# Shared-key and second query-half projections computed already transposed, with new block semaphores and a reordered layer-1 schedule

A Trainium2 kernel in raw Bass, reviewed for correctness before it was run.

## The reference

~~~python
import math
import jax, jax.numpy as jnp
from jax import lax
import numpy as np
D_MODEL = 1024
BATCH = 1
SEQ = 256
DEPTH = 2
N_HEADS = 8
HEAD_DIM = D_MODEL // N_HEADS
ROT_DIM = HEAD_DIM // 4
ROPE_THETA = 500000.0
D_FF = ((8 * D_MODEL // 3 + 255) // 256) * 256
MOBA_BLOCK = 256
MOBA_TOPK = 3
MOBA_Q_CHUNK = 64
SB_Q_BLOCK = 128
N_A_LAYERS = DEPTH // 2
N_B_LAYERS = DEPTH - N_A_LAYERS
DEEPNORM_ALPHA = (2.0 * DEPTH) ** 0.25
DEEPNORM_BETA = (8.0 * DEPTH) ** -0.25
LN_EPS = 1e-5
N_SUB = 3
NEG_INF = -1e30
kernel_name = 'yoco_moba_stickbreak_macaron_deepnorm_adaln'
def layer_norm(x, g, b):
    xf = x.astype(jnp.float32)
    mu = jnp.mean(xf, axis=-1, keepdims=True)
    var = jnp.mean(jnp.square(xf - mu), axis=-1, keepdims=True)
    return ((xf - mu) * lax.rsqrt(var + LN_EPS) * g.astype(jnp.float32) + b.astype(jnp.float32)).astype(x.dtype)
def modulate(x, shift, scale):
    return x * (1.0 + scale[:, None, :]) + shift[:, None, :]
def post_norm_residual(x, y, gate, weight, g, b):
    return layer_norm(DEEPNORM_ALPHA * x + weight * (1.0 + gate[:, None, :]) * y, g, b)
def swiglu(h, w_in, w_out):
    g, u = jnp.split(h @ w_in, 2, axis=-1)
    return (jax.nn.silu(g) * u) @ w_out
def split_heads(t):
    b, s, _ = t.shape
    return t.reshape(b, s, N_HEADS, HEAD_DIM).transpose(0, 2, 1, 3)
def merge_heads(t):
    b, h, s, d = t.shape
    return t.transpose(0, 2, 1, 3).reshape(b, s, h * d)
def partial_rotary(t, pos):
    half = ROT_DIM // 2
    inv_freq = jnp.power(ROPE_THETA, -jnp.arange(half, dtype=jnp.float32) * 2.0 / ROT_DIM)
    ang = pos.astype(jnp.float32)[:, None] * inv_freq[None, :]
    cos = jnp.cos(ang)[None, None]
    sin = jnp.sin(ang)[None, None]
    tr = t[..., :ROT_DIM].astype(jnp.float32)
    t1, t2 = tr[..., :half], tr[..., half:]
    rot = jnp.concatenate([t1 * cos - t2 * sin, t2 * cos + t1 * sin], axis=-1).astype(t.dtype)
    return jnp.concatenate([rot, t[..., ROT_DIM:]], axis=-1)
def _moba_one_sequence(q_b, kb_b, vb_b, idx_b, k_own_b, v_own_b, own_mask, scale):
    h, qc, n_sel = idx_b.shape
    heads = jnp.arange(h)[:, None, None]
    kg = kb_b[heads, idx_b]
    vg = vb_b[heads, idx_b]
    s_sel = jnp.einsum('hqd,hqjkd->hqjk', q_b, kg).reshape(h, qc, -1).astype(jnp.float32) * scale
    s_own = jnp.einsum('hqd,hkd->hqk', q_b, k_own_b).astype(jnp.float32) * scale
    s_own = jnp.where(own_mask[None], s_own, NEG_INF)
    p = jax.nn.softmax(jnp.concatenate([s_sel, s_own], axis=-1), axis=-1).astype(vg.dtype)
    n_k = n_sel * MOBA_BLOCK
    p_sel = p[..., :n_k].reshape(h, qc, n_sel, MOBA_BLOCK)
    p_own = p[..., n_k:]
    return (jnp.einsum('hqjk,hqjkd->hqd', p_sel, vg)
            + jnp.einsum('hqk,hkd->hqd', p_own, v_own_b))
def moba_attention(q, k, v):
    b, h, s, dh = q.shape
    scale = dh ** -0.5
    n_full = s // MOBA_BLOCK
    kbar = k[:, :, :n_full * MOBA_BLOCK].reshape(b, h, n_full, MOBA_BLOCK, dh).astype(jnp.float32).mean(axis=3)
    outs = []
    for t0 in range(0, s, MOBA_Q_CHUNK):
        cur = t0 // MOBA_BLOCK
        own_lo = cur * MOBA_BLOCK
        own_hi = min(own_lo + MOBA_BLOCK, s)
        q_c = q[:, :, t0:t0 + MOBA_Q_CHUNK]
        k_own = k[:, :, own_lo:own_hi]
        v_own = v[:, :, own_lo:own_hi]
        own_mask = (own_lo + jnp.arange(own_hi - own_lo))[None, :] <= (t0 + jnp.arange(MOBA_Q_CHUNK))[:, None]
        n_sel = min(MOBA_TOPK, cur)
        if n_sel == 0:
            sc = jnp.einsum('bhqd,bhkd->bhqk', q_c, k_own).astype(jnp.float32) * scale
            p = jax.nn.softmax(jnp.where(own_mask[None, None], sc, NEG_INF), axis=-1).astype(v.dtype)
            outs.append(jnp.einsum('bhqk,bhkd->bhqd', p, v_own))
        else:
            gate = jnp.einsum('bhqd,bhnd->bhqn', q_c.astype(jnp.float32), kbar[:, :, :cur])
            _, idx = lax.top_k(gate, n_sel)
            kb = k[:, :, :cur * MOBA_BLOCK].reshape(b, h, cur, MOBA_BLOCK, dh)
            vb = v[:, :, :cur * MOBA_BLOCK].reshape(b, h, cur, MOBA_BLOCK, dh)
            o = lax.map(lambda a: _moba_one_sequence(a[0], a[1], a[2], a[3], a[4], a[5], own_mask, scale),
                        (q_c, kb, vb, idx, k_own, v_own))
            outs.append(o)
    return jnp.concatenate(outs, axis=2)
def stick_breaking_attention(q, k, v):
    b, h, s, dh = q.shape
    scale = dh ** -0.5
    outs = []
    for t0 in range(0, s, SB_Q_BLOCK):
        t1 = t0 + SB_Q_BLOCK
        z = jnp.einsum('bhqd,bhkd->bhqk', q[:, :, t0:t1], k[:, :, :t1]).astype(jnp.float32) * scale
        strict = jnp.arange(t1)[None, :] < (t0 + jnp.arange(SB_Q_BLOCK))[:, None]
        log_keep = jnp.where(strict, jax.nn.log_sigmoid(-z), 0.0)
        log_after = lax.cumsum(log_keep, axis=3, reverse=True) - log_keep
        w = jnp.where(strict, jnp.exp(jax.nn.log_sigmoid(z) + log_after), 0.0)
        outs.append(jnp.einsum('bhqk,bhkd->bhqd', w.astype(v.dtype), v[:, :, :t1]))
    return jnp.concatenate(outs, axis=2)
def setup_inputs(seed: int = 0) -> dict:
    key = jax.random.key(seed)
    ks = jax.random.split(key, 14)
    d, f = D_MODEL, D_FF
    nrm = jax.random.normal
    return {
        'x': nrm(ks[0], (BATCH, SEQ, d), jnp.float32),
        'c': nrm(ks[1], (BATCH, d), jnp.float32),
        'w_ada': nrm(ks[2], (DEPTH, d, 3 * N_SUB * d), jnp.float32) * (0.1 * d ** -0.5),
        'b_ada': nrm(ks[3], (DEPTH, 3 * N_SUB * d), jnp.float32) * 0.01,
        'ln_g': 1.0 + 0.02 * nrm(ks[4], (DEPTH, N_SUB, d), jnp.float32),
        'ln_b': 0.02 * nrm(ks[5], (DEPTH, N_SUB, d), jnp.float32),
        'w_ffn_in': nrm(ks[6], (DEPTH, 2, d, 2 * f), jnp.float32) * d ** -0.5,
        'w_ffn_out': nrm(ks[7], (DEPTH, 2, f, d), jnp.float32) * (f ** -0.5 * DEEPNORM_BETA),
        'w_qkv_a': nrm(ks[8], (N_A_LAYERS, d, 3 * d), jnp.float32) * d ** -0.5,
        'w_q_b': nrm(ks[9], (N_B_LAYERS, d, d), jnp.float32) * d ** -0.5,
        'w_kv_ada': nrm(ks[10], (d, 2 * d), jnp.float32) * (0.1 * d ** -0.5),
        'b_kv_ada': nrm(ks[11], (2 * d,), jnp.float32) * 0.01,
        'w_kv_b': nrm(ks[12], (d, 2 * d), jnp.float32) * d ** -0.5,
        'w_o': nrm(ks[13], (DEPTH, d, d), jnp.float32) * (d ** -0.5 * DEEPNORM_BETA),
    }
def reference(x, c, w_ada, b_ada, ln_g, ln_b, w_ffn_in, w_ffn_out, w_qkv_a, w_q_b,
              w_kv_ada, b_kv_ada, w_kv_b, w_o):
    b, s, d = x.shape
    pos = jnp.arange(s)
    cond = jax.nn.silu(c)
    k_sh = None
    v_sh = None
    for l in range(DEPTH):
        if l == N_A_LAYERS:
            kv_mod = (cond @ w_kv_ada + b_kv_ada).reshape(b, 2, d)
            kv = modulate(x, kv_mod[:, 0], kv_mod[:, 1]) @ w_kv_b
            k_sh, v_sh = jnp.split(kv, 2, axis=-1)
            k_sh = split_heads(k_sh)
            v_sh = split_heads(v_sh)
        mod = (cond @ w_ada[l] + b_ada[l]).reshape(b, 3 * N_SUB, d)
        h = modulate(x, mod[:, 0], mod[:, 1])
        x = post_norm_residual(x, swiglu(h, w_ffn_in[l, 0], w_ffn_out[l, 0]), mod[:, 2], 0.5, ln_g[l, 0], ln_b[l, 0])
        h = modulate(x, mod[:, 3], mod[:, 4])
        if l < N_A_LAYERS:
            q, k, v = jnp.split(h @ w_qkv_a[l], 3, axis=-1)
            q = partial_rotary(split_heads(q), pos)
            k = partial_rotary(split_heads(k), pos)
            y = moba_attention(q, k, split_heads(v))
        else:
            q = split_heads(h @ w_q_b[l - N_A_LAYERS])
            y = stick_breaking_attention(q, k_sh, v_sh)
        y = merge_heads(y) @ w_o[l]
        x = post_norm_residual(x, y, mod[:, 5], 1.0, ln_g[l, 1], ln_b[l, 1])
        h = modulate(x, mod[:, 6], mod[:, 7])
        x = post_norm_residual(x, swiglu(h, w_ffn_in[l, 1], w_ffn_out[l, 1]), mod[:, 8], 0.5, ln_g[l, 2], ln_b[l, 2])
    return x
_drawn_inputs = setup_inputs
def setup_inputs(seed=0):
    import zlib
    import numpy as np
    out = dict(_drawn_inputs(seed))
    spreads = {}
    factors = {'b_ada': 8.0, 'b_kv_ada': 8.0}
    for name, (base, spread) in spreads.items():
        noise = np.random.default_rng([zlib.crc32(name.encode()), seed]).standard_normal(out[name].shape)
        drawn = base * np.exp(spread * noise) if base else spread * noise
        out[name] = __import__('jax').numpy.asarray(drawn.astype(out[name].dtype))
    for name, factor in factors.items():
        out[name] = (out[name] * factor).astype(out[name].dtype)
    return out
~~~

## The kernel before

This version passed the check below.

Parts that the change does not touch are left out, as marked.

~~~python
from contextlib import ExitStack
import numpy as np
import concourse.bass as bass
from concourse import mybir
F32 = mybir.dt.float32
F32R = mybir.dt.float32r
BF16 = mybir.dt.bfloat16
ACT = mybir.ActivationFunctionType
ALU = mybir.AluOpType
AX = mybir.AxisListType
P = 128
D = 1024
SEQ = 256
KT = D // P
TT = SEQ // P
HEADS = 8
DH = D // HEADS
ROT = DH // 4
DFF = 2816
STEPS = DFF // 256
DEPTH = 2
ALPHA = (2.0 * DEPTH) ** 0.25
EPS = 1e-5
SCALE = DH ** -0.5
CH = 2048
RAW = 5
STAGED = 8
SPL = 5
MODS = 9
LOG_EXP = "natural_log_exp_and_others"
FFN_CHUNKS = 3 * STEPS
N_FFN = [0] * 4
N_FFN[0] = 0
N_QKV = N_FFN[0] + FFN_CHUNKS
N_WO = [N_QKV + 12, 0]
N_FFN[1] = N_WO[0] + 4
N_KV = N_FFN[1] + FFN_CHUNKS
N_FFN[2] = N_KV + 8
N_Q = N_FFN[2] + FFN_CHUNKS
N_WO[1] = N_Q + 4
N_FFN[3] = N_WO[1] + 4
N_ALL = N_FFN[3] + FFN_CHUNKS
KV = 2
ORDER = [(0, 0), (0, 1), (0, 3), (0, 4), (0, 6), (0, 7), (0, 2), (0, 5),
         (KV, 0), (KV, 1), (1, 0), (1, 1), (0, 8),
         (1, 3), (1, 4), (1, 6), (1, 7), (1, 2), (1, 5), (1, 8)]
UNITS = len(ORDER)
BIAS_AT = [{0: 0, KV: MODS, 1: MODS + 2}[layer] + j for layer, j in ORDER]
def unit(layer, j):
    return ORDER.index((layer, j))
H_OF = [(unit(0, 0), unit(0, 1), None),
# ... lines 52 to 57 left out
GATE_OF = [unit(0, 2), unit(0, 5), unit(0, 8), unit(1, 2), unit(1, 5), unit(1, 8)]
def kept(u):
    return sum(v not in GATE_OF for v in range(2, u + 1))
FIRST_UNIT = [unit(0, 3), unit(KV, 0), unit(1, 3), None]
START_PRODUCTS = (44, 40, 8)
MORE_STEPS = 1
GATE_W = [0.5, 1.0, 0.5, 0.5, 1.0, 0.5]
C_ID, C_TRI, C_CAUSAL, C_STRICT, C_KEEP, C_COS, C_SIN = (
    0, 128, 256, 384, 512, 640, 704)
C_ALL = 768
NORM_OF_FFN = [0, 2, 3, 5]
LAST_CHUNK = [N_FFN[0] + FFN_CHUNKS - 1, N_WO[0] + 3, N_FFN[1] + FFN_CHUNKS - 1,
              N_FFN[2] + FFN_CHUNKS - 1, N_WO[1] + 3, N_FFN[3] + FFN_CHUNKS - 1]
H_OF_FFN = [0, 2, 4, 6]
H_AFTER_NORM = [1, 2, 3, 5, 6]
IN_PAIR = [[N_FFN[f] + (3 * s - 1 if s else 0) for s in range(STEPS)] for f in range(4)]
IN_PAIR[0][1] = 1
QKV_PAIRS = [N_QKV + 2 * i for i in range(6)]
KV_PAIRS = [N_KV + 2 * i for i in range(4)]
Q_PAIRS = [N_Q + 2 * i for i in range(2)]
PAIRS = IN_PAIR[0] + QKV_PAIRS + IN_PAIR[1] + KV_PAIRS + IN_PAIR[2] + Q_PAIRS + IN_PAIR[3]
PROJECTIONS = QKV_PAIRS + KV_PAIRS + Q_PAIRS
TURNED = QKV_PAIRS[:4] + KV_PAIRS[1:3] + Q_PAIRS
def tile_count(pairs, n, t):
    return 2 * pairs.index(n) + t + 1
def half_of(n, half):
    return n + (2 if n < 2 else 1) * half
def out_chunk(f, s):
    return N_FFN[f] + (3 * s + 4 if s < STEPS - 1 else FFN_CHUNKS - 1)
USE_ORDER = []
for _f in range(4):
    for _s in range(STEPS):
        if _f == 0 and _s < 2:
            USE_ORDER += [2 * _s, 2 * _s + 1]
        else:
            USE_ORDER += [IN_PAIR[_f][_s], IN_PAIR[_f][_s] + 1]
        if 1 <= _s <= STEPS - 3:
            USE_ORDER.append(out_chunk(_f, _s - 1))
    USE_ORDER += [out_chunk(_f, STEPS - 3 + i) for i in range(3)]
    USE_ORDER += [list(range(N_QKV, N_FFN[1])), list(range(N_KV, N_FFN[2])), list(range(N_Q, N_FFN[3])), []][_f]
def used(n):
    return USE_ORDER.index(n) + 1
def split_places():
    holders, found = [None] * SPL, []
# ... lines 102 to 106 left out
SPLIT = split_places()
# ... lines 108 to 116 left out
ROW_AT = row_places()
FREED_BY = {unit(KV, 0): 1, unit(1, 3): 2, unit(1, 8): 4}
def build(nc, x, c, w_ada, b_ada, ln_g, ln_b, w_ffn_in, w_ffn_out, w_qkv_a, w_q_b,
          w_kv_ada, b_kv_ada, w_kv_b, w_o, consts, out):
    ctx = ExitStack()
    with ctx:
        def sb(name, shape, dt=F32):
            return ctx.enter_context(nc.sbuf_tensor(name, shape, dt))
        def sem(name):
            return ctx.enter_context(nc.semaphore(name))
# ... lines 127 to 187 left out
        psum = ctx.enter_context(nc.psum_tensor("psum", [P, 8, 512], F32))
# ... lines 189 to 217 left out
        turned = sem("turned")
        h_act = sem("h_act")
        h_dve = sem("h_dve")
        h_hi_ready = sem("h_hi_ready")
        h_lo_ready = sem("h_lo_ready")
        coef_ready = sem("coef_ready")
        silu_ready = sem("silu_ready")
        a_ready = sem("a_ready")
        a_hi_ready = sem("a_hi_ready")
        a_lo_ready = sem("a_lo_ready")
        gate_ready = sem("gate_ready")
        first_tile = sem("first_tile")
        a_turned = sem("a_turned")
        tile_kept = sem("tile_kept")
        tile_turned = sem("tile_turned")
        head_kept = sem("head_kept")
        y_ready = sem("y_ready")
        dve_step = sem("dve_step")
        mean_ready = sem("mean_ready")
        sq_ready = sem("sq_ready")
        sd_ready = sem("sd_ready")
        xn_ready = sem("xn_ready")
        centre_done = sem("centre_done")
        x_scaled_done = sem("x_scaled_done")
        x_ready = sem("x_ready")
        out_done = sem("out_done")
        rope_done = sem("rope_done")
        score_ready = sem("score_ready")
        nmax_ready = sem("nmax_ready")
        exp_done = sem("exp_done")
        prob_ready = sem("prob_ready")
# ... lines 249 to 282 left out
        def slot_of(n):
            return raw[:, n % RAW, :]
        def hi_of(n):
            return w_hi[:, SPLIT[n][0], :]
        def lo_of(n):
            return w_lo[:, SPLIT[n][0], :]
        @block.sync
        def _(sp):
            def load(n, parts):
                if n >= RAW:
                    sp.wait_ge(w_lo_ready, n - RAW + 1)
                elif n >= 1:
                    sp.wait_ge(acc_steps, 2 * (n + 2) + 2)
                for dst, src in parts:
                    sp.dma_start(dst, src).then_inc(raw_in[n % RAW], 16)
            def load_ffn(f):
                w_in, w_out = w_ffn_in[f // 2, f % 2], w_ffn_out[f // 2, f % 2]
# ... lines 300 to 357 left out
        def _(pool):
            def load_unit(u):
# ... lines 360 to 369 left out
                for row in range(8):
                    place, _, free = ROW_AT[u, row]
                    pool.wait_ge(acc_steps, free if free else MORE_STEPS + 16)
                    if row == 2 and u in FREED_BY:
                        pool.wait_ge(x_scaled_done, 2 * FREED_BY[u] + 2)
                    pool.dma_start(ada_rows[place], ada_view(w)[:, row, j * D:(j + 1) * D])\
                        .then_inc(ada_in[place], 16)
# ... lines 377 to 413 left out
        def wait_tile(engine, n, t):
            if t == 0:
                engine.wait_ge(first_tile, PAIRS.index(n) + 1)
            else:
                engine.wait_ge(w_used, used(half_of(n, 1)))
        @block.scalar
        def _(act):
            def split_hi(n):
                act.wait_ge(raw_in[n % RAW], 32 * (n // RAW + 1))
                if SPLIT[n][1] is not None:
                    act.wait_ge(w_used, used(SPLIT[n][1]))
                nc.scalar.activation(hi_of(n), slot_of(n), ACT.Copy).then_inc(w_hi_ready, 1)
            def silu(f, s, t):
                wait_tile(act, IN_PAIR[f][s], t)
                if (f, s) == (0, 1):
                    act.wait_ge(a_ready, step_count(0, 0, t))
                nc.scalar.activation(silu_t[t], step_bank(f, s, t)[:, 0:256], ACT.Silu).then_inc(silu_ready, 1)
            def inner_hi(f, s, t):
                act.wait_ge(a_turned, step_count(f, s, t))
                nc.scalar.activation(inner_part(s, t, 0), inner_bank(f, s, t), ACT.Copy).then_inc(a_hi_ready, 1)
            def ffn(f):
                first_unit, n = FIRST_UNIT[f], N_FFN[f]
# ... lines 436 to 479 left out
                nc.scalar.preload_act_table(ACT.Sqrt)
            def keep_unit(u, tiles=KT):
                act.wait_ge(unit_out, u - 1)
                for k in range(tiles):
# ... lines 484 to 487 left out
            def gate_hi(i, last_use):
                act.wait_ge(w_used, used(last_use))
                act.wait_ge(acc_steps, MORE_STEPS + 8 * GATE_OF[i] + 8)
                nc.scalar.activation(sums_hi, acc[:, :], ACT.Copy).then_inc(sums_hi_ready, 1)
            def load_ln_rows(i):
                if i:
# ... lines 494 to 507 left out
            def h_hi(i, t, pair):
                act.wait_ge(h_dve if pair % 2 else h_act, modulated(i, t, pair // 2))
                nc.scalar.activation(hT_hi[:, 2 * pair:2 * pair + 2, t * P:(t + 1) * P],
                                     h_fulls[t][:, 2 * pair:2 * pair + 2, :], ACT.Copy).then_inc(h_hi_ready, 1)
            def h_half(i, t, half):
                h_pair(i, t, half)
# ... lines 514 to 518 left out
            def deviation(i, t):
# ... lines 520 to 522 left out
                act.wait_ge(sq_ready, 2 * i + t + 1)
                nc.scalar.activation(sd[:, t:t + 1], sq[:, t:t + 1], ACT.Sqrt, scale=1.0 / D, bias=eps_t[:, 0:1])\
                  .then_inc(sd_ready, 1)
            def norm(i, table, ahead):
                h = H_AFTER_NORM[i]
                deviation(i, 0)
                h_tile(h, 0)
                split_hi(ahead)
                deviation(i, 1)
                if table is LOG_EXP:
                    nc.scalar.preload_act_table_set(LOG_EXP)
                else:
                    nc.scalar.preload_act_table(table)
                h_tile(h, 1)
            def keep_yT(layer, h):
                act.wait_ge(pv_ready, HEADS * layer + h + 1)
                nc.scalar.activation(yT_part(h, 0), value_bank(layer, h), ACT.Copy).then_inc(yT_hi_ready, 1)
            def keep_values(n, t, group):
                wait_tile(act, n, t)
                nc.scalar.activation(v_sb[:, t, 512 * group:512 * group + 512], gu[t], ACT.Copy).then_inc(tile_kept, 1)
            def keep_tile(n, t):
                wait_tile(act, n, t)
                nc.scalar.activation(q_tok[t], gu[t], ACT.Copy).then_inc(tile_kept, 1)
            def keep_heads(n, t, side, group, scale=1.0):
                act.wait_ge(tile_turned, tile_count(TURNED, n, t))
                nc.scalar.activation(side[:, 4 * group:4 * group + 4, t * P:(t + 1) * P],
                                     misc[t].rearrange("p (g t) -> p g t", g=4), ACT.Copy, scale=scale)\
                  .then_inc(head_kept, 1)
            nc.scalar.preload_act_table(ACT.Silu)
            act.wait_ge(set_up, 1)
            nc.scalar.activation(neg_ones_r[:, :], neg_ones[:, :], ACT.Copy)
            for r, w in enumerate((ln_g, ln_b)):
                act.dma_start(tmp[0:48, r * P:(r + 1) * P], w.rearrange("l s (k p) -> (l s k) p", p=P))\
                   .then_inc(rows_in, 16)
            for block_, row, b, first, rows in ((0, 0, b_ada[0], 0, 72), (0, 72, b_kv_ada, 0, 8),
                                                (1, 0, b_kv_ada, 8, 8), (1, 8, b_ada[1], 0, 72)):
# ... lines 559 to 563 left out
            act.wait_ge(rows_turned, 1)
            nc.scalar.activation(rowsT[:, :], misc[1][:, 0:256], ACT.Copy).then_inc(rows_ready, 1)
            for half in range(2):
                for t in range(TT):
# ... lines 568 to 584 left out
            def keep_probT(h):
                act.wait_ge(probT_ready, h + 1)
                nc.scalar.activation(qT[:, h, :], y[2 + h % 2][:, 0:SEQ], ACT.Copy)
                nc.scalar.activation(kT[:, h, 0:P], y[2 + h % 2][:, SEQ:384], ACT.Copy).then_inc(probT_kept, 1)
            keep_tile(q0, 0)
            split_hi(n + 3)
            keep_tile(q0, 1)
            act.wait_ge(x_scaled_done, 1)
            keep_heads(q0, 0, qT, 0)
            split_hi(n + 4)
# ... lines 595 to 604 left out
            keep_tile(q1, 1)
            act.wait_ge(x_scaled_done, 2)
            keep_heads(q1, 0, qT, 1)
            soft_exp(0)
# ... lines 609 to 642 left out
            keep_yT(0, 3)
            gate_hi(1, QKV_PAIRS[5])
            split_hi(N_WO[0] + 3)
            keep_yT(0, 4)
            keep_yT(0, 5)
            split_hi(N_WO[0] + 4)
            split_hi(N_WO[0] + 5)
            keep_gate(1)
            keep_yT(0, 6)
            keep_yT(0, 7)
            nc.scalar.preload_act_table(ACT.Sqrt)
            norm(1, ACT.Silu, N_FFN[1] + 2)
            ffn(1)
            norm(2, ACT.Silu, N_KV + 2)
            n = N_KV
            v0, k0, k1, v1 = KV_PAIRS
            keep_values(v0, 0, 0)
            split_hi(n + 3)
            keep_values(v0, 1, 0)
            split_hi(n + 4)
            split_hi(n + 5)
            keep_tile(k0, 0)
            split_hi(n + 6)
            keep_tile(k0, 1)
            keep_heads(k0, 0, kT, 0)
            split_hi(n + 7)
            keep_tile(k1, 0)
            keep_heads(k0, 1, kT, 0)
            split_hi(n + 8)
            keep_tile(k1, 1)
            keep_heads(k1, 0, kT, 1)
            h_pair(4, 1, 0)
            h_pair(4, 1, 1)
            split_hi(n + 9)
            keep_values(v1, 0, 1)
            keep_heads(k1, 1, kT, 1)
            h_tile(4, 0)
            keep_values(v1, 1, 1)
            for pair in range(4):
                h_hi(4, 1, pair)
            ffn(2)
            norm(3, LOG_EXP, N_Q + 2)
            n = N_Q
            q0, q1 = Q_PAIRS
            def stick_logs(h):
                act.wait_ge(z_ready, h + 1)
                if h >= 4:
                    act.wait_ge(pv_ready, HEADS + h - 3)
                nc.scalar.activation(stick[:, h % 4, :], y[h % 4][:, 0:384], ACT.Abs).then_inc(abs_done, 1)
                act.wait_ge(abs_done, h + 1)
                nc.scalar.activation(stick[:, h % 4, :], stick[:, h % 4, :], ACT.Exp, scale=-1.0).then_inc(expn_done, 1)
                act.wait_ge(expn_done, h + 1)
                nc.scalar.activation(stick[:, h % 4, :], stick[:, h % 4, :], ACT.Ln, bias=1.0).then_inc(ln1p_done, 1)
            def stick_weights(h):
                act.wait_ge(stick_ready, h + 1)
                nc.scalar.activation(stick[:, h % 4, :], y[h % 4][:, 0:384], ACT.Exp).then_inc(weight_ready, 1)
            keep_tile(q0, 0)
            split_hi(n + 3)
            keep_tile(q0, 1)
            split_hi(N_WO[1])
            act.wait_ge(x_scaled_done, 2 * 3 + 1)
            keep_heads(q0, 0, qT, 0, SCALE)
            keep_heads(q0, 1, qT, 0, SCALE)
            split_hi(N_WO[1] + 1)
            keep_tile(q1, 0)
            stick_logs(0)
            stick_logs(1)
            act.wait_ge(x_scaled_done, 2 * 3 + 2)
            keep_heads(q1, 0, qT, 1, SCALE)
            split_hi(N_WO[1] + 2)
            keep_tile(q1, 1)
            for h in range(2, HEADS + 3):
                if h < HEADS:
                    stick_logs(h)
                if h <= HEADS + 1:
                    stick_weights(h - 2)
                if h == 2:
                    keep_heads(q1, 1, qT, 1, SCALE)
                if h >= 3:
                    keep_yT(1, h - 3)
                if h == 6:
                    load_ln_rows(4)
                if h == HEADS + 1:
                    split_hi(N_WO[1] + 3)
            gate_hi(4, Q_PAIRS[1])
            split_hi(N_WO[1] + 4)
            split_hi(N_WO[1] + 5)
            keep_gate(4)
            nc.scalar.preload_act_table(ACT.Sqrt)
            norm(4, ACT.Silu, N_FFN[3] + 2)
            ffn(3)
            deviation(5, 0)
            deviation(5, 1)
        @block.vector
        def _(dve):
# ... lines 738 to 742 left out
            def split_lo(n):
                dve.wait_ge(w_hi_ready, n + 1)
                nc.vector.tensor_tensor(lo_of(n), slot_of(n), hi_of(n).bitcast(F32), ALU.subtract)\
                  .then_inc(w_lo_ready, 1)
            def start_rows(m):
                sums = acc0 if m < 4 else acc[:, :]
                dve.wait_ge(staged_in[m], 16)
                for r in range(2):
                    factor, src = cond[:, 2 * (m % 4) + r:2 * (m % 4) + r + 1], staged(m)[:, r, :]
                    if m % 4 == 0 and r == 0:
                        nc.vector.tensor_scalar(sums, src, factor, None, ALU.mult).then_inc(acc_steps, 1)
                        continue
                    dve.wait_ge(acc_steps, 2 * m + r)
# ... lines 756 to 765 left out
            def accumulate(u, q, rows=(0, 1)):
# ... lines 767 to 771 left out
                for r in rows:
# ... lines 773 to 776 left out
                    if q == 0 and r == 0:
                        if u not in GATE_OF:
                            nc.vector.tensor_scalar(acc[:, :], part, factor, None, ALU.mult)\
                              .then_inc(acc_steps, 1)
                            continue
                        dve.wait_ge(bias_in, 16 * GATE_OF.index(u) + 16)
                        base = gate[:, :]
                    else:
# ... lines 785 to 798 left out
            def coefficients(i):
                shift, scale, norm_i = H_OF[i]
                dve.wait_ge(mod_ready, kept(scale))
                a, b = coef[:, i, 0, :], coef[:, i, 1, :]
                both = modT[:, shift:scale + 1, :]
                own(nc.vector.tensor_tensor(both, both, biasT[:, BIAS_AT[shift]:BIAS_AT[scale] + 1, :], ALU.add))
                if norm_i is None:
                    nc.vector.tensor_copy(b, modT[:, shift, :])
                    nc.vector.tensor_scalar_add(a, modT[:, scale, :], 1.0).then_inc(coef_ready, 1)
                    return
                g_t = lnT[:, 0, norm_i * KT:(norm_i + 1) * KT]
# ... lines 810 to 820 left out
            def inner_lo(f, s, t):
                dve.wait_ge(a_hi_ready, step_count(f, s, t))
                nc.vector.tensor_tensor(inner_part(s, t, 1), inner_bank(f, s, t), inner_part(s, t, 0).bitcast(F32),
                                        ALU.subtract).then_inc(a_lo_ready, 1)
            def ffn(f, operands, norm_before=None):
                n, i, first_unit = N_FFN[f], NORM_OF_FFN[f], FIRST_UNIT[f]
                def quarter(s, t):
# ... lines 828 to 903 left out
            def residual(i, t, half):
                if (t, half) == (1, 1):
                    dve.wait_ge(w_used, used(LAST_CHUNK[i]))
                else:
                    dve.wait_ge(y_ready, 3 * i + 2 * t + half + 1)
# ... lines 909 to 923 left out
            def x_scaled(i, t):
                dve.wait_ge(ln_row_in, 32 * (i + 1))
                dve.wait_ge(xn_ready, 4 * i + 2 * t + 2)
                nc.vector.tensor_tensor(x_sb[:, t, :], z[:, t, :], g_row[:, :], ALU.mult).then_inc(x_scaled_done, 1)
            def x_shifted(i, t):
                dve.wait_ge(x_scaled_done, 2 * i + t + 1)
                nc.vector.tensor_tensor(x_sb[:, t, :], x_sb[:, t, :], b_row[:, :], ALU.add).then_inc(x_ready, 1)
            def norm(i):
# ... lines 932 to 999 left out
            def rope(pair, t):
                dve.wait_ge(tile_kept, tile_count(PROJECTIONS, pair, t))
                to = q_tok[t].rearrange("p (g d) -> p g d", g=4)
                x_rot = to[:, :, 0:ROT]
# ... lines 1004 to 1006 left out
                if count > 2:
                    dve.wait_ge(rope_done, count - 2)
                nc.vector.tensor_tensor(rope_cos[t], x_rot, cos_t[t].unsqueeze(1).to_broadcast(wide), ALU.mult)
                own(nc.vector.tensor_tensor(rope_sin[t], x_rot, sin_t[t].unsqueeze(1).to_broadcast(wide), ALU.mult))
# ... lines 1011 to 1013 left out
            def soft_max(h):
                dve.wait_ge(score_ready, h + 1)
                nc.vector.reduce_max(mx[:, h, 0:1], y[h % 2][:, 0:P], AX.X)
                own(nc.vector.reduce_max(mx[:, h, 1:2], y[h % 2][:, P:384], AX.X))
                nc.vector.tensor_scalar(nmx[:, h, :], mx[:, h, :], -SCALE, None, ALU.mult).then_inc(nmax_ready, 1)
            def soft_scale(h):
                dve.wait_ge(exp_done, h + 1)
# ... lines 1021 to 1091 left out
            split_lo(n + 2)
            split_lo(n + 3)
            x_scaled(2, 0)
            x_scaled(2, 1)
            split_lo(n + 4)
            x_shifted(2, 0)
            split_lo(n + 5)
            x_shifted(2, 1)
            split_lo(n + 6)
            coefficients(4)
            split_lo(n + 7)
            split_lo(n + 8)
            for half in range(2):
                h_pair(4, 1, half)
            split_lo(n + 9)
            dve.wait_ge(tile_turned, 12)
            h_tile(4, 0)
            for pair in range(4):
                h_lo(4, 1, pair)
            ffn(2, (5,))
            norm(3)
            n, gate_unit = N_Q, GATE_OF[4]
            split_lo(n + 2)
            accumulate(gate_unit, 0)
            split_lo(n + 3)
            x_scaled(3, 0)
            x_scaled(3, 1)
            split_lo(N_WO[1])
            def stick_sums(h):
                dve.wait_ge(ln1p_done, h + 1)
                if h >= 2:
# ... lines 1123 to 1125 left out
                nc.vector.tensor_tensor(sp_t[:, h % 2, 0:P], sp_t[:, h % 2, 0:P], keep, ALU.mult)
                nc.vector.tensor_tensor(sp_t[:, h % 2, SEQ:384], sp_t[:, h % 2, SEQ:384], keep, ALU.mult)\
                  .then_inc(keepsum_ready, 1)
            for h in range(HEADS + 3):
# ... lines 1130 to 1152 left out
        def _(pe):
            def three(dst, stat, mov, start, stop):
                (s_hi, s_lo), (m_hi, m_lo) = stat, mov
                nc.tensor.matmul(dst, s_hi, m_hi, start=start, stop=False)
# ... lines 1157 to 1189 left out
            def stay_busy(times):
                for _ in range(times):
                    nc.tensor.matmul(gu[0][:, 0:256], zeros[:, 0:P], zeros[:, :], start=True, stop=True)
            def wide(n, t, h=None, between=(None, None)):
                at_k, other = between
                for k in range(KT):
                    if k == at_k:
                        other()
                    if k % 4 == 0:
                        pe.wait_ge(w_lo_ready, n + k // 4 + 1)
                    if k % 2 == 0:
                        if h is not None:
                            pe.wait_ge(h_lo_ready, split_count(h, t, k // 2))
                    last = three(gu[t], h_tok(k, t), w_half(n, k), k == 0, k == KT - 1)
                    if t == 1 and k % 4 == 3:
                        last.then_inc(w_used, 1)
                if t == 0:
                    last.then_inc(first_tile, 1)
            def half_tile(s, t, half):
                n = IN_PAIR[0][s]
                pe.wait_ge(w_lo_ready, half_of(n, half) + 1)
                for k in range(4 * half, 4 * half + 4):
                    if k % 2 == 0:
                        pe.wait_ge(h_lo_ready, split_count(0, t, k // 2))
                    last = three(step_bank(0, s, t), h_tok(k, t), w_half(n, k), k == 0, k == KT - 1)
                if t == 1:
                    last.then_inc(w_used, 1)
                elif half == 1:
                    last.then_inc(first_tile, 1)
            def sum_start(sums, dst, tiles, first=False):
                for k in tiles:
                    last = nc.tensor.matmul(dst[:, k:k + 1], sums[:, k * P:(k + 1) * P], one[:, :],
                                            start=first and k == tiles[0], stop=True, skip_group_check=True)
                return last
            def add_rows(n, operand, t, halves=(0, 1), first=False, last=False):
# ... lines 1225 to 1231 left out
                return end
            def last_rows(chunks, operands, ready, i, between=None):
                for half in range(2):
                    for c in (1, 2):
                        if half == 0:
                            pe.wait_ge(w_lo_ready, chunks[c] + 1)
                            ready(c, 0)
                        end = add_rows(chunks[c], operands[c], 0, (half,), last=c == 2)
# ... lines 1240 to 1248 left out
                for c in range(3):
                    add_rows(chunks[c], operands[c], 1, (1,), last=c == 2).then_inc(w_used, 1)
            def lead(n, i):
                wide(n, 0, H_AFTER_NORM[i], between=(6, lambda: turn_normed(i, 1)))
# ... lines 1253 to 1259 left out
            def inner_done(f, s, t):
                pe.wait_ge(a_lo_ready, step_count(f, s, t))
            def ffn(f, norm_before=None):
                first_unit, h, pairs = FIRST_UNIT[f], H_OF_FFN[f], IN_PAIR[f]
                if f == 0:
# ... lines 1265 to 1271 left out
                    o = out_chunk(f, 0)
                    pe.wait_ge(w_lo_ready, o + 1)
                    inner_done(f, 0, 0)
                    add_rows(o, inner(0), 0, first=True)
                    inner_done(f, 0, 1)
                    add_rows(o, inner(0), 1, first=True).then_inc(w_used, 1)
                else:
                    if norm_before is None:
# ... lines 1280 to 1282 left out
                    if f == 2:
                        pe.wait_ge(tile_kept, tile_count(PROJECTIONS, KV_PAIRS[3], 1))
                    wide(pairs[0], 1, h)
                    turn_inner(f, 0, 0)
                for s in range(2 if f == 0 else 1, STEPS):
# ... lines 1288 to 1305 left out
                    o = out_chunk(f, s - 1)
                    pe.wait_ge(w_lo_ready, o + 1)
                    add_rows(o, inner(s - 1), 0, first=s == 1)
                    if s == STEPS - 2:
                        continue
                    inner_done(f, s - 1, 1)
                    add_rows(o, inner(s - 1), 1, first=s == 1).then_inc(w_used, 1)
                i = NORM_OF_FFN[f]
                inner_done(f, STEPS - 2, 1)
                spread_gate(i)
                steps = [STEPS - 3 + c for c in range(3)]
                last_rows([out_chunk(f, s) for s in steps], [inner(s) for s in steps],
                          lambda c, t: inner_done(f, STEPS - 3 + c, t), i,
                          between=lambda: turn_inner(f, STEPS - 1, 1))
            def turn_tile(n, t):
                count = tile_count(TURNED, n, t)
                if n in QKV_PAIRS:
                    pe.wait_ge(rope_done, count)
                else:
                    pe.wait_ge(tile_kept, tile_count(PROJECTIONS, n, t))
                if count > 2:
                    pe.wait_ge(head_kept, count - 2)
                for g in range(4):
                    last = nc.tensor.transpose(misc[t][:, g * P:(g + 1) * P], q_tok[t][:, g * P:(g + 1) * P], ident)
                last.then_inc(tile_turned, 1)
            def project(n, t, between=(None, None)):
                pe.wait_ge(tile_kept, 2 * PROJECTIONS.index(n) - 2 + t + 1)
                wide(n, t, between=between)
            def weigh_values(layer, h, first, second):
                if layer == 0:
                    pe.wait_ge(probT_kept, h + 1)
                if h >= 2:
                    pe.wait_ge(yT_lo_ready, HEADS * layer + h - 1)
                dst = value_bank(layer, h)
                nc.tensor.matmul(dst, v_sb[:, 0, h * DH:(h + 1) * DH], first, start=True, stop=False)
                nc.tensor.matmul(dst[:, P:SEQ], v_sb[:, 1, h * DH:(h + 1) * DH], second, start=False, stop=True)\
                  .then_inc(pv_ready, 1)
            def heads_pair(j):
                return lambda jj, t: tuple(yT_part(2 * j + jj, low)[:, t * P:(t + 1) * P] for low in range(2))
            def output_rows(layer, j, tiles=(0, 1), halves=(0, 1)):
                pe.wait_ge(yT_lo_ready, HEADS * layer + 2 * j + 2)
                pe.wait_ge(w_lo_ready, N_WO[layer] + j + 1)
                for t in tiles:
                    end = add_rows(N_WO[layer] + j, heads_pair(j), t, halves, first=j == 0)
                if t == 1:
                    end.then_inc(w_used, 1)
            def output_end(layer, between=None):
                last_rows([N_WO[layer] + j for j in (1, 2, 3)], [heads_pair(j) for j in (1, 2, 3)],
                          lambda c, t: pe.wait_ge(yT_lo_ready, HEADS * layer + 4 + 2 * c), 3 * layer + 1, between)
            pe.wait_ge(set_up, 1)
            pe.wait_ge(cst_in, 16)
# ... lines 1357 to 1373 left out
            pe.wait_ge(acc_steps, 17)
            sum_start(acc, misc[1][:, 8:16], range(4, KT), True).then_inc(start_sums, 1)
            pe.wait_ge(x_in[1], 16)
            turn_x(0, 1)
# ... lines 1378 to 1384 left out
            def scores(h):
                pe.wait_ge(head_kept, 4 * (h // 4) + 4)
                if h >= 2:
                    pe.wait_ge(exp_done, h - 1)
# ... lines 1389 to 1391 left out
                nc.tensor.matmul(s[:, P:384], qT[:, h, P:SEQ], kT[:, h, :], start=True, stop=False)
                nc.tensor.matmul(s[:, SEQ:384], ident_b, causal_b, start=False, stop=True).then_inc(score_ready, 1)
            def turn_probs(h):
                pe.wait_ge(prob_ready, h + 1)
# ... lines 1396 to 1435 left out
            scores(7)
            pe.wait_ge(head_kept, 8)
            pe.wait_ge(tile_kept, tile_count(PROJECTIONS, v0, 1))
            for h in (0, 1):
                weigh_values(0, h, qT[:, h, :], kT[:, h, 0:P])
            project(v1, 1)
            turn_probs(6)
            turn_probs(7)
            for h in (2, 3):
                weigh_values(0, h, qT[:, h, :], kT[:, h, 0:P])
            pe.wait_ge(probT_kept, 8)
            output_rows(0, 0)
            pe.wait_ge(tile_kept, tile_count(PROJECTIONS, v1, 1))
            for h in (4, 5):
                weigh_values(0, h, qT[:, h, :], kT[:, h, 0:P])
            output_rows(0, 1, (0,))
            spread_gate(1)
            for h in (6, 7):
                weigh_values(0, h, qT[:, h, :], kT[:, h, 0:P])
            output_end(0)
            ffn(1, 1)
            v0, k0, k1, v1 = KV_PAIRS
            lead(v0, 2)
            wide(v0, 1, 3)
            project(k0, 0)
            project(k0, 1)
            turn_tile(k0, 0)
            project(k1, 0)
            turn_tile(k0, 1)
            pe.wait_ge(x_ready, 2 * 2 + 2)
            turn_x(4, 1)
            turn_x(4, 0)
            project(k1, 1)
            turn_tile(k1, 0)
            project(v1, 0)
            turn_tile(k1, 1)
            project(v1, 1)
            pe.wait_ge(tile_kept, tile_count(PROJECTIONS, v1, 0))
            pe.wait_ge(head_kept, 12)
            ffn(2)
            q0, q1 = Q_PAIRS
            lead(q0, 3)
            wide(q0, 1, 5)
            project(q1, 0, between=(3, lambda: (turn_tile(q0, 0), turn_tile(q0, 1))))
            def stick_scores(h):
                pe.wait_ge(head_kept, 12 + 2 * (h // 4) + 2)
                s = y[h % 4]
                nc.tensor.matmul(s[:, 0:SEQ], kT[:, h, 0:P], qT[:, h, :], start=True, stop=True)
                nc.tensor.matmul(s[:, SEQ:384], kT[:, h, P:SEQ], qT[:, h, P:SEQ], start=False, stop=True,
                                 skip_group_check=True).then_inc(z_ready, 1)
            def stick_log_weights(h):
                pe.wait_ge(keepsum_ready, h + 1)
                s, first, second = y[h % 4], sp_t[:, h % 2, 0:SEQ], sp_t[:, h % 2, SEQ:384]
                for dst, stat, mov in ((s[:, 0:SEQ], tri, first), (s[:, P:SEQ], neg_ones[:, :], second),
                                       (s[:, SEQ:384], tri, second), (s[:, 0:P], ident_b, strict_b),
                                       (s[:, SEQ:384], ident_b, strict_b)):
                    last = nc.tensor.matmul(dst, stat, mov, start=False, stop=True, skip_group_check=True)
                last.then_inc(stick_ready, 1)
            for h in range(HEADS + 3):
                if h < HEADS:
                    stick_scores(h)
                if h == 1:
                    project(q1, 1, between=(4, lambda: turn_tile(q1, 0)))
                if h == 2:
                    turn_tile(q1, 1)
                if h == HEADS + 1:
                    output_rows(1, 0, (0,), (0,))
                if 2 <= h <= HEADS + 1:
                    stick_log_weights(h - 2)
                if h == HEADS + 2:
                    output_rows(1, 0, (0,), (1,))
                if h == 3:
                    pe.wait_ge(tile_kept, tile_count(PROJECTIONS, q1, 1))
                if h >= 3:
                    pe.wait_ge(weight_ready, h - 2)
                    weigh_values(1, h - 3, stick[:, (h - 3) % 4, 0:SEQ], stick[:, (h - 3) % 4, SEQ:384])
            output_rows(1, 1, (0,))
            output_rows(1, 0, (1,))
            pe.wait_ge(head_kept, 16)
            output_end(1, lambda: spread_gate(4))
            ffn(3, 4)
_INS = ["x", "c", "w_ada", "b_ada", "ln_g", "ln_b", "w_ffn_in", "w_ffn_out", "w_qkv_a", "w_q_b",
        "w_kv_ada", "b_kv_ada", "w_kv_b", "w_o"]
def shape_constants():
    row, col = np.arange(P)[:, None], np.arange(P)[None, :]
    a = np.zeros((P, C_ALL), np.float32)
    a[:, C_ID:C_ID + P] = row == col
    a[:, C_TRI:C_TRI + P] = np.where(row >= col, -1.0, 0.0)
    a[:, C_CAUSAL:C_CAUSAL + P] = np.where(col > row, -1e30, 0.0)
    a[:, C_STRICT:C_STRICT + P] = np.where(row >= col, -1e30, 0.0)
    a[:, C_KEEP:C_KEEP + P] = row < col
    half = ROT // 2
    freq = np.power(np.float32(500000.0), -np.arange(half, dtype=np.float32) * np.float32(2.0) / np.float32(ROT))
    angle = np.arange(SEQ, dtype=np.float32)[:, None] * freq.astype(np.float32)[None, :]
    for t in range(TT):
        for at in (ROT * t, ROT * t + half):
            a[:, C_COS + at:C_COS + at + half] = np.cos(angle[t * P:(t + 1) * P])
            a[:, C_SIN + at:C_SIN + at + half] = np.sin(angle[t * P:(t + 1) * P])
    return a
def kernel(**inputs):
# ... lines 1536 to 1540 left out
    for name in _INS:
        a = np.ascontiguousarray(inputs[name])
        arrays["in_" + name] = a
        args.append(nc.dram_tensor("in_" + name, a.shape, mybir.dt.from_np(a.dtype), kind="ExternalInput").ap())
    arrays["in_consts"] = shape_constants()
    args.append(nc.dram_tensor("in_consts", (P, C_ALL), F32, kind="ExternalInput").ap())
    args.append(nc.dram_tensor("out", (1, SEQ, D), F32, kind="ExternalOutput").ap())
# ... lines 1548 to 1551 left out
~~~

## The change

The layer-1 keys and the second half of its queries are needed as head-dim by token. Instead of projecting them token-major, copying to `q_tok` and transposing on the tensor engine, the new `project_heads` makes the weight columns of one head stationary and streams all 256 tokens of `hT`, so each PSUM block is already a head of `kT` or `qT`. `keep_block` copies each block out, and `block_ready` and `block_kept` hand the two `gu` banks back and forth. The lists behind the older counters shrink to match, and the query blocks are spread between the first stick-breaking heads.

~~~diff
--- before.py
+++ after.py
@@ -74,11 +74,13 @@
 IN_PAIR[0][1] = 1
 QKV_PAIRS = [N_QKV + 2 * i for i in range(6)]
 KV_PAIRS = [N_KV + 2 * i for i in range(4)]
 Q_PAIRS = [N_Q + 2 * i for i in range(2)]
-PAIRS = IN_PAIR[0] + QKV_PAIRS + IN_PAIR[1] + KV_PAIRS + IN_PAIR[2] + Q_PAIRS + IN_PAIR[3]
-PROJECTIONS = QKV_PAIRS + KV_PAIRS + Q_PAIRS
-TURNED = QKV_PAIRS[:4] + KV_PAIRS[1:3] + Q_PAIRS
+KEY_PAIRS = KV_PAIRS[1:3] + Q_PAIRS[1:]
+VALUE_PAIRS = [KV_PAIRS[0], KV_PAIRS[3]]
+PAIRS = IN_PAIR[0] + QKV_PAIRS + IN_PAIR[1] + VALUE_PAIRS + IN_PAIR[2] + Q_PAIRS[:1] + IN_PAIR[3]
+PROJECTIONS = QKV_PAIRS + VALUE_PAIRS + Q_PAIRS[:1]
+TURNED = QKV_PAIRS[:4] + Q_PAIRS[:1]
 def tile_count(pairs, n, t):
     return 2 * pairs.index(n) + t + 1
 def half_of(n, half):
     return n + (2 if n < 2 else 1) * half
@@ -229,8 +231,10 @@
         first_tile = sem("first_tile")
         a_turned = sem("a_turned")
         tile_kept = sem("tile_kept")
         tile_turned = sem("tile_turned")
+        block_ready = sem("block_ready")
+        block_kept = sem("block_kept")
         head_kept = sem("head_kept")
         y_ready = sem("y_ready")
         dve_step = sem("dve_step")
         mean_ready = sem("mean_ready")
@@ -539,8 +543,15 @@
                 nc.scalar.activation(yT_part(h, 0), value_bank(layer, h), ACT.Copy).then_inc(yT_hi_ready, 1)
             def keep_values(n, t, group):
                 wait_tile(act, n, t)
                 nc.scalar.activation(v_sb[:, t, 512 * group:512 * group + 512], gu[t], ACT.Copy).then_inc(tile_kept, 1)
+            def keep_block(n, b):
+                if b < 3:
+                    act.wait_ge(block_ready, 3 * KEY_PAIRS.index(n) + b + 1)
+                else:
+                    act.wait_ge(w_used, used(n + 1))
+                dst, scale = (qT[:, 4 + b, :], SCALE) if n in Q_PAIRS else (kT[:, 4 * KEY_PAIRS.index(n) + b, :], 1.0)
+                nc.scalar.activation(dst, gu[b % 2][:, 0:SEQ], ACT.Copy, scale=scale).then_inc(block_kept, 1)
             def keep_tile(n, t):
                 wait_tile(act, n, t)
                 nc.scalar.activation(q_tok[t], gu[t], ACT.Copy).then_inc(tile_kept, 1)
             def keep_heads(n, t, side, group, scale=1.0):
@@ -659,24 +670,24 @@
             keep_values(v0, 0, 0)
             split_hi(n + 3)
             keep_values(v0, 1, 0)
             split_hi(n + 4)
+            keep_block(k0, 0)
             split_hi(n + 5)
-            keep_tile(k0, 0)
+            keep_block(k0, 1)
             split_hi(n + 6)
-            keep_tile(k0, 1)
-            keep_heads(k0, 0, kT, 0)
+            keep_block(k0, 2)
+            keep_block(k0, 3)
             split_hi(n + 7)
-            keep_tile(k1, 0)
-            keep_heads(k0, 1, kT, 0)
+            keep_block(k1, 0)
             split_hi(n + 8)
-            keep_tile(k1, 1)
-            keep_heads(k1, 0, kT, 1)
+            keep_block(k1, 1)
             h_pair(4, 1, 0)
             h_pair(4, 1, 1)
+            keep_block(k1, 2)
+            keep_block(k1, 3)
             split_hi(n + 9)
             keep_values(v1, 0, 1)
-            keep_heads(k1, 1, kT, 1)
             h_tile(4, 0)
             keep_values(v1, 1, 1)
             for pair in range(4):
                 h_hi(4, 1, pair)
@@ -702,23 +713,23 @@
             split_hi(N_WO[1])
             act.wait_ge(x_scaled_done, 2 * 3 + 1)
             keep_heads(q0, 0, qT, 0, SCALE)
             keep_heads(q0, 1, qT, 0, SCALE)
+            act.wait_ge(x_scaled_done, 2 * 3 + 2)
+            keep_block(q1, 0)
+            stick_logs(0)
+            keep_block(q1, 1)
+            stick_logs(1)
             split_hi(N_WO[1] + 1)
-            keep_tile(q1, 0)
-            stick_logs(0)
-            stick_logs(1)
-            act.wait_ge(x_scaled_done, 2 * 3 + 2)
-            keep_heads(q1, 0, qT, 1, SCALE)
-            split_hi(N_WO[1] + 2)
-            keep_tile(q1, 1)
+            keep_block(q1, 2)
             for h in range(2, HEADS + 3):
                 if h < HEADS:
                     stick_logs(h)
                 if h <= HEADS + 1:
                     stick_weights(h - 2)
                 if h == 2:
-                    keep_heads(q1, 1, qT, 1, SCALE)
+                    keep_block(q1, 3)
+                    split_hi(N_WO[1] + 2)
                 if h >= 3:
                     keep_yT(1, h - 3)
                 if h == 6:
                     load_ln_rows(4)
@@ -1103,9 +1114,8 @@
             split_lo(n + 8)
             for half in range(2):
                 h_pair(4, 1, half)
             split_lo(n + 9)
-            dve.wait_ge(tile_turned, 12)
             h_tile(4, 0)
             for pair in range(4):
                 h_lo(4, 1, pair)
             ffn(2, (5,))
@@ -1330,8 +1340,28 @@
                 last.then_inc(tile_turned, 1)
             def project(n, t, between=(None, None)):
                 pe.wait_ge(tile_kept, 2 * PROJECTIONS.index(n) - 2 + t + 1)
                 wide(n, t, between=between)
+            def project_heads(n, blocks=range(4), between=(None, None)):
+                at_k, other = between
+                for b in blocks:
+                    count = 4 * KEY_PAIRS.index(n) + b
+                    if b < 2 and n != KEY_PAIRS[1]:
+                        pe.wait_ge(tile_kept, tile_count(PROJECTIONS, n - 2, b))
+                    else:
+                        pe.wait_ge(block_kept, count - 1)
+                    for k in range(KT):
+                        if k == at_k:
+                            other()
+                        if k % 4 == 0:
+                            pe.wait_ge(w_lo_ready, n + k // 4 + 1)
+                        m, at = n + k // 4, (k % 4) * 512 + b * P
+                        last = three(gu[b % 2][:, 0:SEQ], (hi_of(m)[:, at:at + P], lo_of(m)[:, at:at + P]),
+                                     (hT_hi[:, k, :], hT_lo[:, k, :]), k == 0, k == KT - 1)
+                        if b == 3 and k % 4 == 3:
+                            last.then_inc(w_used, 1)
+                    if b < 3:
+                        last.then_inc(block_ready, 1)
             def weigh_values(layer, h, first, second):
                 if layer == 0:
                     pe.wait_ge(probT_kept, h + 1)
                 if h >= 2:
@@ -1456,30 +1486,28 @@
             ffn(1, 1)
             v0, k0, k1, v1 = KV_PAIRS
             lead(v0, 2)
             wide(v0, 1, 3)
-            project(k0, 0)
-            project(k0, 1)
-            turn_tile(k0, 0)
-            project(k1, 0)
-            turn_tile(k0, 1)
+            project_heads(k0)
             pe.wait_ge(x_ready, 2 * 2 + 2)
             turn_x(4, 1)
             turn_x(4, 0)
-            project(k1, 1)
-            turn_tile(k1, 0)
+            project_heads(k1)
+            pe.wait_ge(block_kept, 7)
             project(v1, 0)
-            turn_tile(k1, 1)
+            pe.wait_ge(block_kept, 8)
             project(v1, 1)
             pe.wait_ge(tile_kept, tile_count(PROJECTIONS, v1, 0))
-            pe.wait_ge(head_kept, 12)
             ffn(2)
             q0, q1 = Q_PAIRS
             lead(q0, 3)
             wide(q0, 1, 5)
-            project(q1, 0, between=(3, lambda: (turn_tile(q0, 0), turn_tile(q0, 1))))
+            project_heads(q1, (0,), between=(6, lambda: (turn_tile(q0, 0), turn_tile(q0, 1))))
             def stick_scores(h):
-                pe.wait_ge(head_kept, 12 + 2 * (h // 4) + 2)
+                if h < 4:
+                    pe.wait_ge(head_kept, 10)
+                else:
+                    pe.wait_ge(block_kept, 8 + h - 3)
                 s = y[h % 4]
                 nc.tensor.matmul(s[:, 0:SEQ], kT[:, h, 0:P], qT[:, h, :], start=True, stop=True)
                 nc.tensor.matmul(s[:, SEQ:384], kT[:, h, P:SEQ], qT[:, h, P:SEQ], start=False, stop=True,
                                  skip_group_check=True).then_inc(z_ready, 1)
@@ -1493,26 +1521,26 @@
                 last.then_inc(stick_ready, 1)
             for h in range(HEADS + 3):
                 if h < HEADS:
                     stick_scores(h)
-                if h == 1:
-                    project(q1, 1, between=(4, lambda: turn_tile(q1, 0)))
-                if h == 2:
-                    turn_tile(q1, 1)
+                if h == 1 or h == 2:
+                    project_heads(q1, (h,))
                 if h == HEADS + 1:
                     output_rows(1, 0, (0,), (0,))
                 if 2 <= h <= HEADS + 1:
                     stick_log_weights(h - 2)
                 if h == HEADS + 2:
                     output_rows(1, 0, (0,), (1,))
+                if h == 2:
+                    project_heads(q1, (3,))
                 if h == 3:
-                    pe.wait_ge(tile_kept, tile_count(PROJECTIONS, q1, 1))
+                    pe.wait_ge(block_kept, 12)
                 if h >= 3:
                     pe.wait_ge(weight_ready, h - 2)
                     weigh_values(1, h - 3, stick[:, (h - 3) % 4, 0:SEQ], stick[:, (h - 3) % 4, SEQ:384])
             output_rows(1, 1, (0,))
             output_rows(1, 0, (1,))
-            pe.wait_ge(head_kept, 16)
+            pe.wait_ge(head_kept, 10)
             output_end(1, lambda: spread_gate(4))
             ffn(3, 4)
 _INS = ["x", "c", "w_ada", "b_ada", "ln_g", "ln_b", "w_ffn_in", "w_ffn_out", "w_qkv_a", "w_q_b",
         "w_kv_ada", "b_kv_ada", "w_kv_b", "w_o"]
~~~

## The check

The check is the build for the chip, then a run in the instruction-level simulator with its race detector on. The run must end, and the outputs must be finite and agree with the reference within bounds. The ways it can end:

A. it passes
B. a data race: two accesses to the same memory (SBUF, PSUM or DRAM) that nothing orders, a PSUM bank conflict among them
C. a semaphore race: a wait that different increments can meet, or an increment or clear that is not ordered with a wait and can change what the wait sees
D. deadlock or hang: instructions wait on each other for ever, whether the build finds the cycle, the simulator stops, or the run times out
E. NaN or inf turns up in an output or on the way
F. wrong values: finite, but they differ from the reference by more than the check allows
G. a read of memory that was never written or still holds another tile's data, or an access out of bounds
H. the build refuses the kernel: no space, an operand or instruction that the hardware rules do not allow, or a check of the builder such as low-precision accumulation
I. the chip stops the program with an error

## The review, before the run

**Matmul form.** A matmul gives stationary-transposed times moving (the Trainium skill, "TensorE: Matmul & The Clock Gate"). The stationary operand is `hi_of(m)[:, at:at + P]`, the moving one `hT_hi[:, k, :]`, so the result is 128 head dims by 256 tokens.
- The offset `(k % 4) * 512 + b * P` fits a 2048-wide chunk of four k rows. Block b is the head that `keep_heads` took as g = b.
- The hi/lo product in `three` is symmetric in its operands. `SCALE` is still applied to q1.
- Each block opens with `k == 0` as start, and only columns 0:256 are written and read.

**Counters rebuilt from lists.**
- `tile_kept`: 12 after QKV, v0 gives 13 and 14, v1 gives 15 and 16, q0 gives 17 and 18. `project(v1, 0)` waits for 13.
- `first_tile`: 11+6+11+2 = 30 before FFN 2, whose first pair has index 30 and waits for 31.
- `tile_turned` and `head_kept`: 8 after layer 0, then 9 and 10 for q0. The literals 12, 14 and 16 became 10 or were dropped.

**`gu` reuse.**
- k0 blocks 0 and 1 wait for `tile_kept` 13 and 14; blocks 2 and 3 wait for `block_kept` 1 and 2.
- k1 waits for 3, 4, 5, 6. The v1 tiles wait for 7 and 8.
- q1 blocks 0 and 1 wait for `tile_kept` 17 and 18; blocks 2 and 3 wait for `block_kept` 9 and 10.
- Each wait names the previous occupant of that bank. Layer-1 `weigh_values` starts after `block_kept` 12.

**`block_ready` and `w_used`.** Three `block_ready` increments per pair match `3 * KEY_PAIRS.index(n) + b + 1`. Block 3 uses `w_used` at k = 3 and k = 7, so each weight chunk is released after its last pass and `USE_ORDER` still holds. `keep_block(n, 3)` waits for `used(n + 1)`, the end of the block.

**Removed `dve.wait_ge(tile_turned, 12)`.** It held back `h_tile(4, 0)`.
- For `hT`: the DVE's lo write follows ACT's hi write. ACT does that after `keep_values(v1, 0, 1)`, hence after `project(v1, 0)`. Tile 1 follows `keep_values(v1, 1, 1)`.
- For `q_tok`, should `h_fulls[0]` share its space: the KV phase no longer writes or reads it.

**`qT` over `z`.** The `x_scaled_done` waits suggest shared space. `x_scaled_done` 8 now precedes `keep_block(q1, 0)`, so all of `qT[:, 4:8]` is covered. `gate_hi(4, Q_PAIRS[1])` waits for q1's first chunk, which now falls at block 3, k = 3. That is still the last read of `hT[:, 0:4]`.

**Scores.** For h ≥ 4, `block_kept` 8+h-3 gives 9 to 12, exactly the block of head h. `kT` is covered by the earlier wait for 8.

**Deadlock, KV phase.** With five slots, chunk n+7 should reuse k0's first chunk and n+8 its second. Both splits come after `keep_block(k0, 3)`. n+9 comes after `keep_block(k1, 3)`. k1's own chunks, n+4 and n+5, are split before ACT needs any k1 block. `keep_block(k1, 2)` follows `h_pair(4, 1, …)`, which needs `turn_x`, and PE issues that before k1.

**Deadlock, Q phase.** ACT alternates `keep_block(q1, 0)`, `stick_logs(0)`, `keep_block(q1, 1)`, `stick_logs(1)`. PE issues block 0, score 0, score 1, block 1 without needing later ACT work. Block 3 needs `block_kept` 10, and `stick_log_weights(0)` ahead of it needs only `stick_sums(0)`.

**Least trusted place.** `split_hi(N_WO[1] + 2)` now sits behind `stick_weights(0)`, which depends on the DVE's `stick_sums(0)`. The matching `split_lo` is in the DVE loop that is not shown. A cycle needs that `split_lo` ahead of `stick_sums(0)`. In the old order its `split_hi` came after `stick_logs(1)`, so such a placement would have stalled the first head for nothing. A stale literal count in the omitted lines is the other remaining risk.

**PSUM.** The q0 transposes inside q1's open group go to `misc`, a different bank. The zero region is one bank (the Trainium skill, "PSUM — Partial Sum Buffer"), so the group survives.

Chances: A 86%, B 4%, C 1%, D 5%, E 0.5%, F 2%, G 0.5%, H 1%, I 0%.

Forecast: A

## The result

The version passed the check. It also gave the right result on a Trainium2 chip.

## Which parts matter

Each of these was run through the same check:

- the change without its part at lines 1468 to 1481 (from `project(k1, 1)`) of the kernel before: was refused by the build ("ValueError: 86 is not in list /   line 1574, in kernel: build(nc, *args) /   line 1162, in build: @block.tensor")
- the change without its part at lines 1497 to 1514 (from `if h == 1:`) of the kernel before: was refused by the build ("ValueError: 125 is not in list /   line 1576, in kernel: build(nc, *args) /   line 1162, in build: @block.tensor")

## Why

The pass covers the whole change. The line-by-line reasons below come from the printed code, and the slips are not run unless marked.

**Lists and callers.** Keys and the second query half left `PAIRS`, `PROJECTIONS` and `TURNED`. Two runs put old tensor-engine code back against the new lists, and the build refused both. `KV_PAIRS` is [82, 84, 86, 88] and `Q_PAIRS` is [123, 125]. The old `project(k1, 1)` evaluates `PROJECTIONS.index(n)` for 86: "86 is not in list". The old `project(q1, 1, ...)` does the same for 125. These runs show that lists and callers must move together. They stop before any simulation and say nothing about the synchronisation.

**Literal counts.** `TURNED` now has five pairs, so `tile_turned` and `head_kept` each end at 10. The old `dve.wait_ge(tile_turned, 12)` and `pe.wait_ge(head_kept, 12)` could never be met. Nor could the old `stick_scores` wait, which asked for 14 and then 16, or the later `head_kept` wait for 16. The change drops these, makes them 10 or, for heads 4 to 7, waits on `block_kept` instead. Any one left behind would hang.

**The two `gu` banks.** Each block waits for the copy that empties its bank.
- k0: `tile_kept` 13 and 14, then `block_kept` 1 and 2.
- k1: `block_kept` 3 to 6. v1: 7 and 8.
- q1: `tile_kept` 17 and 18, then `block_kept` 9 and 10.

The exception `n != KEY_PAIRS[1]` matters, because k1 follows another block pair rather than a token-major tile. Writing `count - 2` in place of `count - 1` would let PE overwrite a bank still being copied.

**Weight release.** A chunk is now read by four blocks. `if b == 3 and k % 4 == 3` raises `w_used` once per chunk, on its last pass, in `USE_ORDER`. Raising it in every block would free the split slot early and push every later count ahead.

**Query blocks among the heads.** On PE, block 0 comes before `stick_scores(0)`, block 1 follows `stick_scores(1)`, and block 2 follows `stick_scores(2)`. Then come `stick_log_weights(0)` and block 3. ACT takes block 0, the logs of head 0, block 1, the logs of head 1, and block 2. `stick_logs(2)`, `stick_weights(0)` and block 3 follow. ACT waits for block 2 before the logs of head 2, and PE issues block 2 without needing those logs. PE holds block 3 for `block_kept` 10, which ACT raises before `stick_logs(1)`. No cycle appears in the printed lines. Heads 4 to 7 wait for `block_kept` 9 to 12, the blocks that fill `qT[:, 4:8]`.

**Shared SBUF.** `act.wait_ge(x_scaled_done, 2 * 3 + 2)` stands before the first `qT` block. The old code waited for 7 before group 0 and for 8 before group 1. A block spans both token halves, but it belongs to group 1, so 8 is the matching count.

**Not settled.** The storage behind `h_fulls`, `q_tok`, `z` and `value_bank`, the result of `split_places`, and the DVE loop of the stick phase are left out. Why `tile_turned` 12 was once needed is therefore an inference. No run isolates any single wait, so which of them are strictly needed is open.

## On a chip

The version gave the right result on a Trainium2 chip, so correctness there is shown for what was run. The Trainium skill, "PSUM — Partial Sum Buffer", says that the hardware does not stall a matmul and a ScalarE read that meet in one bank and quadrant, so other timings rest on the waits rather than on that run. Nothing shown gives the speed gained.

## The review in hindsight

The forecast was right. The deciding step was to recompute every counter from the shortened lists and match each `gu` bank's wait to its previous occupant: "k1 waits for 3, 4, 5, 6. The v1 tiles wait for 7 and 8." Checking the leftover literals ("12, 14 and 16 became 10 or were dropped") closed the likeliest hang.

Its least trusted place, `split_hi(N_WO[1] + 2)` behind `stick_weights(0)`, depended on a DVE loop that is left out. It stated what a cycle would need there and kept D at 5%. The pass closes that doubt.

The argument on `gate_hi(4, Q_PAIRS[1])` was weaker than it could be. It called the wait the last read of `hT[:, 0:4]`, although where `sums_hi` lives is left out. ACT runs `gate_hi(4, ...)` after `keep_yT(1, 7)`, and PE reaches the layer-1 value products only after `block_kept` 12. Every q1 block is therefore finished by then, wherever `sums_hi` lies.

## What to carry to other kernels

When members leave a list that feeds semaphore counts, find every caller that looks them up and every literal written for the old length. In the two runs above a stale caller failed in the build with "is not in list"; a literal such as `wait_ge(head_kept, 12)` passes through no lookup, so recompute by hand both the count it should wait for and the semaphore's final total. When a weight chunk is read by more passes than before, check that its release sits on the last pass, and that each bank's wait names the copy that emptied it.
